# A change to a kernel

A Trainium2 kernel in raw Bass. Each change is traced through the code before it is run; then its result is given, and at the end why.

## The inputs

From the reference program:

~~~python
D_MODEL = 1024
BATCH = 1
SEQ = 256
DEPTH = 1
DEC_BATCH = 8
DEC_SEQ = 8
PAST_LEN = 2048
PAGE_SIZE = 128
D_CONF = D_MODEL
CONF_KERNEL = 31
D_SSM = D_MODEL
SSM_HEAD_DIM = 64
SSM_HEADS = D_SSM // SSM_HEAD_DIM
SSM_GROUPS = 2
SSM_HPG = SSM_HEADS // SSM_GROUPS
SSM_STATE = 128
SSM_CONV = 4
SSD_CHUNK = 128
XBC_DIM = D_SSM + 2 * SSM_GROUPS * SSM_STATE
D_MIX = D_CONF + D_SSM
IN_COLS = 2 * D_CONF + D_SSM + XBC_DIM + SSM_HEADS
MOE_GROUPS = 4
EXPERTS_PER_GROUP = 8
N_EXPERTS = MOE_GROUPS * EXPERTS_PER_GROUP
TOP_K_INNER = 2
D_EXPERT = D_MODEL // 2
EPS = 1e-6
kernel_name = 'hymba_conformer_ssd_hmoe_step'
~~~

The reference program's inputs, by name, type and shape:

~~~text
x_prompt: float32 [1, 256, 1024]
x_sample: float32 [8, 8, 1024]
state_conf_conv: float32 [1, 8, 30, 1024]
state_ssm_conv: float32 [1, 8, 3, 1536]
state_ssm: float32 [1, 8, 16, 64, 128]
ln_mix: float32 [1, 1024]
w_in: float32 [1, 1024, 4624]
conf_dw_w: float32 [1, 31, 1024]
conf_dw_b: float32 [1, 1024]
conf_ln_g: float32 [1, 1024]
conf_ln_b: float32 [1, 1024]
ssm_conv_w: float32 [1, 4, 1536]
ssm_conv_b: float32 [1, 1536]
ssm_dt_bias: float32 [1, 16]
ssm_a_log: float32 [1, 16]
ssm_d: float32 [1, 16]
ssm_norm_g: float32 [1, 1024]
w_out: float32 [1, 2048, 1024]
ln_ffn: float32 [1, 1024]
router_group_w: float32 [1, 1024, 4]
router_group_b: float32 [1, 4]
router_expert_w: float32 [1, 4, 1024, 8]
router_expert_b: float32 [1, 4, 8]
expert_w_gate: float32 [1, 32, 1024, 512]
expert_w_up: float32 [1, 32, 1024, 512]
expert_w_down: float32 [1, 32, 512, 1024]
ln_final: float32 [1024]
~~~

## The kernel

This version passes the check below. Parts that the changes do not touch are left out, as marked.

~~~python
from contextlib import ExitStack
import concourse.bass as bass
from concourse import mybir
ALU = mybir.AluOpType
ACT = mybir.ActivationFunctionType
AX = mybir.AxisListType
F32 = mybir.dt.float32
I32 = mybir.dt.int32
P = 128
D = 1024
KD = D // P
TP = 256
NB, TB = 8, 8
TS = NB * TB
T = TP + TS
TILES = [(0, 128), (128, 128), (256, 64)]
NC = D // P
KW = 31
HIST = KW - 1
SW = 4
SH = SW - 1
H, HD, NS, G = 16, 64, 128, 2
XBC = D + 2 * G * NS
XC_N = XBC // P
C_UA, C_UB, C_Z, C_X, C_DT = 0, D, 2 * D, 3 * D, 3 * D + XBC
SEQ_W = HIST + TB
U_W = HIST + TP + NB * SEQ_W
XSEQ_W = SH + TB
X_W = SH + TP + NB * XSEQ_W
# ... lines 30 to 36 left out
R = 6
# ... lines 38 to 41 left out
    units = []
    for i in range(NE // 2):
        units += [(m, 2 * i + j) for j in range(2) for m in range(2)]
        if i:
            units += [(2, 2 * i - 2), (2, 2 * i - 1)]
    return units + [(2, NE - 2), (2, NE - 1)]
# ... lines 48 to 77 stand in the diff
    jobs += [((kind, 0, q), "act") for kind in ("yd", "st") for q in range(2)]
    jobs += [(("xT2",), "dve"), (("bc2",), "dve"), (("ac2",), "act"), (("seg2",), "act")]
    jobs += [(("eb2", g), "act") for g in range(G)]
    jobs += [(("hpT", q), "act") for q in range(2)] + [(("st", 1, q), "dve") for q in range(2)]
    jobs += [(("yo", q), "dve") for q in range(2)] + [(("yd", 1, q), "dve") for q in range(2)]
    jobs += [(("yds", g), "dve") for g in range(G)]
    for b in STATE_ORDER:
        jobs += [(("h0T", b, 0), "act"), (("h0T", b, 1), "dve")]
    jobs += [(("yos",), "dve"), (("yoT",), "dve")]
    for c in range(2):
        jobs += [(("sts", c, q), "dve") for q in range(2)]
    jobs += [((name,), "act") for name in ("rms4", "rms14", "rms", "rms1")]
    for c in range(2, NC):
        jobs += [(("sts", c, q), "dve") for q in range(2)]
    jobs += [(("out", 0, q), "dve") for q in range(2)] + [(("out", 1, 0), "dve")]
    jobs += [(("h2", 0, q), "dve") for q in range(2)] + [(("out", 1, 1), "dve")]
    jobs += [(("h2", 1, q), "dve") for q in range(2)] + [(("outs",), "dve")]
    jobs += [(("lg",), "dve")] + [(("h2", 2, q), "dve") for q in range(2)]
    jobs += [(("lg2",), "dve"), (("rank",), "dve"), (("first",), "dve"), (("slots",), "dve")]
    return jobs
JOBS = bank_jobs()
J = {name: n for n, (name, _) in enumerate(JOBS)}
N_CONV = J[("ac", 0)]
OUT_JOBS = [("out", r, q) for r in range(2) for q in range(2)] + [("outs",)]
def bank_table():
    fixed = {("yos",): 2, ("mean",): 3}
    aside = {J[("mean",)]: [("mean",)], J[("h0T", 0, 0)]: [("yos",)], J[("yoT",)]: OUT_JOBS, J[("h2", 0, 0)]: [("lg",)]}
    until = {name: J[name] + 1 for name in (("yos",), ("lg",))}
    until.update({name: len(JOBS) for name in OUT_JOBS})
    until[("mean",)] = J[("seg", 0, 2)]
    banks, prev, last, held, own = [], [], {}, {}, {}
    b = -1
    for n, (name, _) in enumerate(JOBS):
        for wide in aside.get(n, []):
# ... lines 112 to 114 left out
            own[wide], held[k] = k, until[wide]
            b = k
        if name in own:
# ... lines 118 to 128 left out
def moe_jobs():
    tokens = lambda i: [("tokens", (i, h), "xgt", 2 * i + h + 1) for h in range(2)]
    down = lambda i: [("down", 2 * i + j, "yo", 2 * i + j + 1) for j in range(2)]
    jobs = tokens(0)
    for i in range(NE // 2):
        jobs += [("gate", 2 * i + j, "hid", 2 * i + j + 1) for j in range(2)]
        jobs += tokens(i + 1) if i + 1 < NE // 2 else []
        jobs += down(i - 1) if i else []
        jobs += [("hidden", i, "hidt", i + 1)]
    return jobs + down(NE // 2 - 1)
# ... lines 139 to 144 left out
def build(nc, A, O):
    hn_dram = nc.dram_tensor("hn_scratch", (T, D), F32).ap()
    with ExitStack() as ctx:
        def sb(name, shape, dt=F32):
            return ctx.enter_context(nc.sbuf_tensor(name, shape, dt))
        sems = {}
        def S(name):
            if name not in sems:
                sems[name] = ctx.enter_context(nc.semaphore("s_" + name))
            return sems[name]
        bank = [ctx.enter_context(nc.psum_tensor(f"bank{i}", [P, 512], F32)) for i in range(8)]
        ring = sb("ring", [P, R, UNIT])
        xv = sb("x_v_y", [P, 3 * D + 2 * NC * T])
        xtf, vy = xv[:, 0:3 * D], xv[:, 3 * D:]
        xt = xtf.rearrange("p (r d) -> p r d", r=3)
# ... lines 160 to 169 stand in the diff
        masks = sb("masks", [P, 5 * P])
        tri, later, before, ones = (masks[:, P * i:P * i + P] for i in range(4))
        trib, laterb = (masks[:, 4 * P + TS * i:4 * P + TS * i + TS] for i in range(2))
        bmask = sb("bmask", [P, NB])
        bmask4 = sb("bmask4", [P, NB // 2])
        par = sb("par", [P, NC, N_PAR])
        spar = sb("spar", [P, XC_N, SW + 1])
        lnmix = sb("lnmix", [P, KD])
        lnffn = sb("lnffn", [P, KD])
        dtb = sb("dtb", [P, H])
        alog = sb("alog", [P, H])
        dsk = sb("dsk", [P, NC])
        ssq = sb("ssq", [P, 8])
        rst = sb("rst", [P, 8])
        dtk = sb("dtk", [P, 3, H])
        dta = sb("dta", [P, 3, H])
        sp = sb("sp", [P, 5, 3 * H])
        dte = sb("dte", [P, 2, H])
        dt2 = sb("dt2", [P, 4, H // G])
        u = ra[:, 0:NC * U_W].rearrange("p (c t) -> p c t", c=NC)
        u_seq = u[:, :, HIST + TP:].rearrange("p c (b w) -> p c b w", b=NB)
# ... lines 191 to 215 stand in the diff
        h0t = [ra[:, D * i:D * i + D] for i in range(4)]
        smask = [ring[:, 5, H * P * r:H * P * r + H * P].rearrange("p (h i) -> p h i", h=H) for r in range(2)]
        smask2 = xtf[:, 2304:2816].rearrange("p (h i) -> p h i", h=H // G)
        xw = [ring[:, 4, D * r:D * r + D] for r in range(2)]
        xw2 = xtf[:, 2304:2816]
        cm = ring[:, 4, 2 * D:2 * D + G * 576].rearrange("p (g x) -> p g x", g=G)
# ... lines 222 to 227 left out
        ebd = sp[:, 0:2, :].rearrange("p a b -> p (a b)")[:, 0:TS].rearrange("p (c b) -> p c b", c=NC)
        h0 = [ring[:, (N_MIX + c // 4) % R, D * (c % 4):D * (c % 4) + D].rearrange("p (b n) -> p b n", b=NB)
              for c in range(NC)]
        vsq = yt
        rs = ra[:, 0:2 * T].rearrange("p (g t) -> p g t", g=G)
# ... lines 233 to 235 left out
        xgt = zf[:, 0:D].rearrange("p (k s) -> p k s", k=KD)
        xgt_more = zf[:, 0:512].rearrange("p (k s) -> p k s", k=KD)
        hidt = xcx[:, 4096:4608].rearrange("p (k s) -> p k s", k=4)
        hidt_more = xcx[:, 4096:4352].rearrange("p (k s) -> p k s", k=4)
# ... lines 240 to 242 left out
        yo = zf[:, D:2 * D]
        yo_more = [zf[0:CAP, 512:1024], zf[0:CAP, 2048:2560]]
        wr = zf[:, 2048:2048 + KD * 36].rearrange("p (k n) -> p k n", k=KD)
        rbias = zf[:, 2336:2372]
# ... lines 247 to 297 left out
        def wait(eng, sem, value):
            if isinstance(value, int) and value <= 0:
                return
            eng.wait_ge(sem, value)
        def wait_apart(eng, sem, value):
            eng.wait_ge(S("ident"), 1)
            eng.wait_ge(sem, value)
        filled = S("filled")
        free = {"act": S("act_read"), "dve": S("dve_read")}
        def take(pe, *name):
            n = J[name]
            if PREV[n] is not None:
                pe.wait_ge(free[JOBS[PREV[n]][1]], RANK[PREV[n]] + 1)
            return bank[BANK[n]]
        def got(eng, *name):
            eng.wait_ge(filled, J[name] + 1)
            return bank[BANK[J[name]]]
# ... lines 315 to 317 left out
        def after_read(eng, *name):
            eng.wait_ge(*read_of(name))
        ring_in = [S(f"ring_in{s}") for s in range(R)]
        def landed(eng, unit):
            n = UNITS.index(unit)
            eng.wait_ge(ring_in[n % R], 16 * (n // R + 1))
# ... lines 324 to 339 left out
        w_in = A["w_in"][0].rearrange("(p k) c -> p k c", k=KD)
# ... lines 341 to 346 left out
        def _(sp_):
            def load_x(r, sem):
                t0, n = TILES[r]
                src = A["x_prompt"][0, t0:t0 + n, :] if r < 2 else A["x_sample"].rearrange("b t d -> (b t) d")
                sp_.dma_start(xt[0:n, r, :], src).then_inc(sem, 16)
# ... lines 352 to 358 left out
            def slot_free(n):
                if n >= R:
                    old = UNITS[n - R]
                    if old == "o3":
                        sp_.wait_ge(filled, J[("outs",)] + 1)
                    elif old[0] == "o":
                        sp_.wait_ge(S("wo_used"), int(old[1]) + 1)
                    else:
                        sp_.wait_ge(filled, J[last[old]] + 1)
            def load_unit(n):
# ... lines 369 to 371 left out
                else:
                    c0 = col[kind] + 512 * i
                    dst, src = ring[:, n % R, :].rearrange("p (k c) -> p k c", k=KD), w_in[:, :, c0:c0 + 512]
                sp_.dma_start(dst, src).then_inc(ring_in[n % R], 16)
# ... lines 376 to 393 left out
            def load_states(half):
                slot_free(N_MIX + half)
                for c in range(4 * half, 4 * half + 4):
                    sp_.dma_start(h0[c], pair(A["state_ssm"], c)).then_inc(S(f"h0_in{half}"), 16)
            load_states(0)
            sp_.wait_ge(filled, J[("seg", 1, 3)] + 1)
            load_unit(n_o0 + 2)
            sp_.wait_ge(S("x_out"), 16 * (1 + SH))
# ... lines 402 to 407 left out
            sp_.wait_ge(filled, J[("yos",)] + 1)
# ... lines 409 to 414 left out
            for c in range(NC):
                sp_.wait_ge(S("h0_new"), c + 1)
                sp_.dma_start(pair(O["new_ssm_sample"], c), h0[c]).then_inc(S(f"h0_out{c // 4}"), 16)
# ... lines 418 to 426 left out
            sp_.wait_ge(filled, J[("sts", NC - 1, 1)] + 1)
# ... lines 428 to 434 left out
            sp_.wait_ge(filled, J[("lg2",)] + 1)
# ... lines 436 to 480 left out
            sp_.dma_start(few[:, 0:512], y_few[0:TS, :]).then_inc(S("y_out"), 16)
# ... lines 482 to 484 left out
        def _(pool):
            own = [0]
            def link(ins):
                own[0] += 1
                ins.then_inc(S("pool_own"), 1)
                pool.wait_ge(S("pool_own"), own[0])
# ... lines 491 to 493 left out
            for m in (ident, before, later):
# ... lines 495 to 497 left out
            pool.memset(u[:, :, 0:HIST], 0.0)
            link(pool.memset(xb[:, :, 0:SH], 0.0))
            sel = lambda o, pat, op, fill, base, cm: pool.affine_select(
                out=o, in_=o, compare_op=op, fill=fill, base=base, pattern=pat, channel_multiplier=cm)
            sel(ident[:, :], [[-1, P]], ALU.not_equal, 1.0, 0, 1).then_inc(S("ident"), 1)
# ... lines 503 to 505 left out
            sel(trib[0:TS, :], [[1, TS]], ALU.is_ge, 0.0, 0, -1)
            link(sel(laterb[0:TS, :], [[-1, TS]], ALU.is_gt, 0.0, 0, 1))
            for m in (trib, laterb):
                v = m[0:TS, :].rearrange("p (b i) -> p b i", b=NB)
                link(sel(v, [[-TB, NB], [0, TB]], ALU.is_ge, 0.0, 0, 1))
                link(sel(v, [[TB, NB], [0, TB]], ALU.is_ge, 0.0, TB - 1, -1))
            link(sel(bmask[0:TS, :], [[-TB, NB]], ALU.is_ge, 0.0, 0, 1))
            link(sel(bmask[0:TS, :], [[TB, NB]], ALU.is_ge, 0.0, TB - 1, -1))
            for m in (trib, laterb, bmask):
                link(pool.tensor_copy(m[TS:P, :], m[0:TS, :]))
            link(pool.tensor_tensor(bmask4[:, :], bmask[:, 0:4], bmask[:, 4:8], ALU.add))
            pool.memset(dtk[:, :, :], 0.0).then_inc(S("consts"), 1)
            w4 = lambda w, k, n: bc(w[:, 0:n, k:k + 1].unsqueeze(3), [P, n, NB, TB])
            acc = xtf[:, 512:1024].rearrange("p (c b t) -> p c b t", c=NC, b=NB)
            tmp4 = tmp[:, 0:NC * TS].rearrange("p (c b t) -> p c b t", c=NC, b=NB)
            def gate(c):
# ... lines 522 to 529 stand in the diff
                    pool.wait_ge(*read_of(("cst", 1, 1)))
                    link(pool.tensor_tensor(acc, u_seq[:, :, :, 0:TB], w4(par, 0, NC), ALU.mult))
                    return link(pool.tensor_tensor(acc, acc, w4(par, R_DWB, NC), ALU.add))
                link(pool.tensor_tensor(tmp4, u_seq[:, :, :, k:k + TB], w4(par, k, NC), ALU.mult))
                if k < KW - 1:
                    return link(pool.tensor_tensor(acc, acc, tmp4, ALU.add))
                pool.wait_ge(filled, J[("us", 1)] + 1)
                out = vv[:, :, TP:T].rearrange("p c (b t) -> p c b t", b=NB)
# ... lines 538 to 544 left out
            assert k <= HIST - TB + 1
            pool.wait_ge(S("glu"), NC)
            for k in range(k, KW):
                tap(k)
            pool.wait_ge(filled, J[("in", "x", 3)] + 1)
            link(pool.memset(cm, 0.0))
            pool.wait_ge(S("dta"), 1)
            pool.tensor_tensor(smask2, bc(laterb[:, :].unsqueeze(1), [P, H // G, TS]),
                               bc(dta2.unsqueeze(2), [P, H // G, TS]), ALU.mult).then_inc(S("smask2"), 1)
            pool.wait_ge(filled, J[("in", "x", 7)] + 1)
            for r in range(2):
# ... lines 556 to 562 stand in the diff
            pool.wait_ge(S("u_out"), 16 * (1 + NB))
            link(pool.tensor_tensor(acc, xb_seq[:, :, :, 0:TB], w4(spar, 0, XC_N), ALU.mult))
            link(pool.tensor_tensor(acc, acc, w4(spar, SW, XC_N), ALU.add))
            for k in range(1, SW):
                link(pool.tensor_tensor(tmp4, xb_seq[:, :, :, k:k + TB], w4(spar, k, XC_N), ALU.mult))
                ins = pool.tensor_tensor(acc, acc, tmp4, ALU.add)
                if k < SW - 1:
# ... lines 570 to 573 left out
            for r in range(2):
                pool.wait_ge(S("dte"), r + 1)
                after_read(pool, "xT", r, 1)
                pool.tensor_tensor(xw[r].rearrange("p (h c) -> p h c", h=H),
                                   xdt[r].rearrange("p (h c) -> p h c", h=H),
                                   bc(dte[:, r, :].unsqueeze(2), [P, H, HD]), ALU.mult).then_inc(S("xw"), 1)
                if r == 0:
                    pool.wait_ge(S("xact_s"), 1)
                    diag = cm.rearrange("p g (b w) -> p g b w", w=TB * NB + TB)[:, :, :, 0:TB]
                    pool.tensor_copy(diag, xc[:, NC + G:NC + 2 * G, TP:T].rearrange("p g (b t) -> p g b t", b=NB))\
# ... lines 584 to 604 left out
            pool.wait_ge(filled, J[("outs",)] + 1)
# ... lines 606 to 610 left out
            for i in range(NE // 2):
                wait(pool, S("xg_T"), 2 * i)
# ... lines 613 to 638 left out
        def _(pe):
            pe.wait_ge(S("ident"), 1)
            for r, (t0, n) in enumerate(TILES):
                pe.wait_ge(S("xn"), r + 1)
                for q in range(2):
                    pt = take(pe, "xt", r, q)
                    for k in range(4):
                        ins = pe.transpose(pt[:, P * k:P * k + n], xt[0:n, r, 4 * q + k:D:KD], ident[0:n, 0:n])
                    ins.then_inc(filled, 1)
            pe.wait_ge(*read_of(("xt", 2, 1)))
            def project(name, unit, c):
                pt = take(pe, *name)
                if unit is None:
                    w, m = wdt, H
                else:
                    w, m = landed(pe, unit).rearrange("p (k c) -> p k c", k=KD)[:, :, P * c:P * c + P], P
                for k in range(KD):
                    ins = pe.matmul(pt[0:m, 0:T], w[:, k, :], ht[:, k, :], start=k == 0, stop=k == KD - 1)
                ins.then_inc(filled, 1)
# ... lines 658 to 671 stand in the diff
                        pt = take(pe, "cst", h, q)
                        for c in range(4):
                            cc = 4 * q + c
                            ins = pe.transpose(pt[:, 120 * c:120 * c + 120], cstate[h][:, P * cc:P * cc + P],
# ... lines 676 to 710 stand in the diff
                for i, chunk in enumerate(chunks):
                    j = 32 * (i % 4)
                    ins = pe.matmul(pt[j:j + 32, 0:T], ones[:, 0:32], chunk, start=i < 4, stop=i >= len(chunks) - 4)
                ins.then_inc(filled, 1)
            def total(name, quarters):
                after_read(pe, name + "4")
                pe.matmul(take(pe, name)[:, 0:T], ones[:, :], quarters, start=True, stop=True).then_inc(filled, 1)
            def z_tile(c):
                project(("in", "z", c), f"z{c // 4}", c % 4)
            def scan_x(r):
                tt = toks(r)
                for q in range(2):
                    pe.wait_ge(S("xact"), q + 1)
                    pt = take(pe, "xT", r, q)
                    for k in range(4):
                        ins = pe.transpose(pt[:, P * k:P * k + P], xc[:, 4 * q + k, tt], ident[:, :])
                    ins.then_inc(filled, 1)
            def scan_a(r):
                tt = toks(r)
                pe.wait_ge(S("xact"), 3)
                pt = take(pe, "bc", r)
                for g in range(G):
                    pe.transpose(pt[:, P * g:P * g + P], xc[:, NC + g, tt], ident[:, :])
                for g in range(G):
                    ins = pe.matmul(pt[:, 256 + P * g:256 + P * g + P], xc[:, NC + g, tt], xc[:, NC + G + g, tt],
# ... lines 736 to 738 left out
                pt = take(pe, "ac", r)
                pe.matmul(pt[:, 0:H], later[:, :], dta[:, r, :], start=True, stop=True).then_inc(filled, 1)
                pe.wait_ge(S("smask"), r + 1)
                for q in range(4):
                    pt = take(pe, "seg", r, q)
# ... lines 744 to 758 left out
            def scan_states(r):
                pe.wait_ge(S("xw"), r + 1)
                for q in range(2):
                    pt = take(pe, "st", r, q)
# ... lines 763 to 767 left out
            half = lambda g: slice(TS * g, TS * g + TS)
            tt2 = slice(TP, T)
            def scan_sample():
                pe.wait_ge(S("xact_s"), 1)
                pt = take(pe, "xT2")
                for k in range(4):
                    ins = pe.transpose(pt[:, P * k:P * k + P], xcs[:, P * k:P * k + P], ident[:, :])
                ins.then_inc(filled, 1)
                pt = take(pe, "bc2")
                pe.transpose(pt[:, 0:P], xcs[:, 4 * P:5 * P], ident[:, :])
                for g in range(G):
                    ins = pe.matmul(pt[half(g), P:P + TS], xc[:, NC + g, tt2], xc[:, NC + G + g, tt2],
                                    start=True, stop=True)
                ins.then_inc(filled, 1)
                pt = take(pe, "ac2")
                for g in range(G):
                    pe.matmul(pt[half(g), 0:8], trib[half(g), :], dta2[half(g), :], start=True, stop=True)
                    ins = pe.matmul(pt[half(g), 8:16], laterb[half(g), :], dta2[half(g), :], start=True, stop=True)
                ins.then_inc(filled, 1)
                pe.wait_ge(S("smask2"), 1)
                pt = take(pe, "seg2")
                for k in range(8):
                    for g in range(G):
                        ins = pe.matmul(pt[half(g), TS * k:TS * k + TS], smask2[half(g), k, :], trib[half(g), :],
                                        start=True, stop=True)
                ins.then_inc(filled, 1)
                for g in range(G):
                    pt = take(pe, "eb2", g)
                    for k in range(8):
                        ins = pe.matmul(pt[64 * (k % 2):64 * (k % 2) + 64, NB * (k // 2):NB * (k // 2) + NB],
                                        bc(dta2[half(g), k:k + 1], [TS, HD]), bmask[half(g), :],
                                        start=True, stop=True)
                    ins.then_inc(filled, 1)
            z_tile(0)
# ... lines 802 to 815 stand in the diff
            pe.wait_ge(S("conv_s"), 1)
            chunk_sums("mean4", [vv[:, c, :] for c in range(NC)])
            z_tile(3)
            total("mean", lnr)
            z_tile(4)
            scan_x(0)
            z_tile(5)
            scan_a(0)
            z_tile(6)
# ... lines 825 to 828 left out
            for q in range(2):
                pt = take(pe, "eb", q)
# ... lines 831 to 837 left out
            z_tile(7)
# ... lines 839 to 842 left out
            for q in range(2):
                pt = take(pe, "hpT", q)
                for k in range(4):
                    ins = pe.transpose(pt[:, P * k:P * k + P], hp[:, 4 * q + k, :], ident[:, :])
# ... lines 847 to 849 left out
            for q in range(2):
                pt = take(pe, "yo", q)
                for k in range(4):
                    ins = pe.matmul(pt[:, P * k:P * k + P], hpt[:, 4 * q + k, :], xc[:, NC + G + q, toks(1)],
# ... lines 854 to 875 left out
            for i in range(NB // 2):
                for b in STATE_ORDER[2 * i + 2:2 * i + 4]:
                    states_T(b)
                for g in range(G):
                    for j in range(2):
                        b = STATE_ORDER[2 * i + j]
                        after_read(pe, "h0T", b, g)
                        rows, c0 = TS * g + 32 * j, TS * b + 32 * j
# ... lines 884 to 886 left out
                ins.then_inc(S("yos_b") if i < NB // 2 - 1 else filled, 1)
# ... lines 888 to 963 left out
            logits(take(pe, "lg2"), 2).then_inc(filled, 1)
# ... lines 965 to 1002 left out
            slot_values(take(pe, "slots")).then_inc(filled, 1)
# ... lines 1004 to 1042 left out
            def down_half(to, x, wd, q):
                for k in range(4):
                    for h in range(2):
                        c0 = D * k + 512 * q + 256 * h
# ... lines 1047 to 1131 left out
        def _(act):
            act.wait_ge(S("eps"), 1)
            act.activation(rst[:, 7:8], ssq[:, 7:8], ACT.Sqrt)
            for r, (t0, n) in enumerate(TILES):
                act.wait_ge(S(f"x_in{r}"), 16)
                act.activation(yf[0:n, D:2 * D], xt[0:n, r, :], ACT.Square, accum_out=ssq[0:n, r:r + 1])\
                    .then_inc(S("sq"), 1)
# ... lines 1139 to 1144 stand in the diff
            ld(alog[:, :], row("ssm_a_log", H))
            for hh in range(2):
                ld(dsk[64 * hh:64 * hh + 64, :], A["ssm_d"][0:1, hh:H:2].to_broadcast([HD, NC]))
# ... lines 1148 to 1166 stand in the diff
                    for c in range(4):
# ... lines 1168 to 1201 stand in the diff
                    act.wait_ge(S("dt_abs"), 1)
# ... lines 1203 to 1216 stand in the diff
            def scan_a(r):
                act.activation(dte[:, r, :], got(act, "ac", r)[:, 0:H], ACT.Exp).then_inc(free["act"], 1)
                after_read(act, "ac", r)
                act.sem_inc(S("dte"), 1)
                for q in range(4):
                    act.activation(seg[r][:, 4 * q:4 * q + 4, :], c4(got(act, "seg", r, q)), ACT.Exp)\
                        .then_inc(free["act"], 1)
            def quarters(name, dst):
# ... lines 1225 to 1239 stand in the diff
            act.wait_ge(S("xconv_s"), 1)
            act.activation(xcs[:, 0:4 * P].rearrange("p (k g t) -> p k g t", k=4, g=G),
                           xc[:, 0:NC, TP:T].rearrange("p (g k) t -> p k g t", g=G), ACT.Silu)
            act.activation(xcs[:, 4 * P:5 * P].rearrange("p (g t) -> p g t", g=G), xc[:, NC:NC + G, TP:T], ACT.Silu)\
# ... lines 1244 to 1254 stand in the diff
            act.activation(vsq, vv[:, :, :], ACT.Square).then_inc(S("vsq"), 1)
            z_tile(6, ACT.Copy)
            quarters("var4", lnr)
            scan_a(1)
            for q in range(2):
# ... lines 1260 to 1262 left out
            z_tile(7, ACT.Copy)
            for q in range(2):
                act.activation(yt[:, 4 * q:4 * q + 4, toks(0)], c4(got(act, "yd", 0, q)), ACT.Copy)\
                    .then_inc(free["act"], 1)
            for q in range(2):
                act.activation(hp[:, 4 * q:4 * q + 4, :], c4(got(act, "st", 0, q)), ACT.Copy).then_inc(free["act"], 1)
# ... lines 1269 to 1273 left out
            for g in range(G):
# ... lines 1275 to 1277 left out
            for q in range(2):
                act.activation(hpt[:, 4 * q:4 * q + 4, :], c4(got(act, "hpT", q)), ACT.Copy).then_inc(free["act"], 1)
            after_read(act, "in", "z", 7)
            act.activation(zz[:, 6:8, :], zz[:, 6:8, :], ACT.Silu).then_inc(S("z_done"), 1)
            act.wait_ge(S("v_norm"), 1)
            def v_silu(c):
                act.activation(vv[:, c, :], vv[:, c, :], ACT.Silu, scale=par[:, c, R_LNG:R_LNG + 1],
                               bias=par[:, c, R_LNB:R_LNB + 1]).then_inc(S("v_done"), 1)
            for c in range(4):
                v_silu(c)
            for c, b in enumerate(STATE_ORDER):
# ... lines 1289 to 1291 left out
                act.activation(h0t[c % 4][:, 0:512], pt[:, :], ACT.Copy).then_inc(free["act"], 1)
# ... lines 1293 to 1324 left out
            def silu(e):
                b = e % 2
                act.wait_ge(S("gu_done"), e + 1)
                wait(act, S("hid"), e - 1)
                act.activation(sil[b], job_bank("gate", e)[0:CAP, :], ACT.Silu).then_inc(S("sil"), 1)
# ... lines 1330 to 1336 left out
            for i in range(NE // 2):
# ... lines 1338 to 1343 left out
                wait(act, S("dn_done"), 2 * i)
# ... lines 1345 to 1347 left out
            with act.If(over > CAP):
                with act.Fori(0, MAXPASS - 1) as q:
                    with act.Fori(0, NE) as e:
                        n = q * NE + e
                        act.wait_ge(S("sl_gu"), n + 1)
                        act.activation(sil[0], b_gu[0:CAP, :], ACT.Silu).then_inc(S("sl_sil"), 1)
# ... lines 1354 to 1382 left out
            act.wait_ge(S("u_out"), 16 * (1 + NB))
        @block.vector
        def _(dve):
            own = [0]
            def link(ins):
                own[0] += 1
                ins.then_inc(S("dve_own"), 1)
                dve.wait_ge(S("dve_own"), own[0])
# ... lines 1391 to 1413 left out
            def conv(src, dst, w, bias_row, taps, chunks, ready, sem, step, between=None):
                n = 0
                for c0 in range(0, chunks, 2):
# ... lines 1417 to 1419 left out
                    for k in range(taps):
                        for c in (c0, c0 + 1):
                            v, acc = src[:, c, k:k + TP], bank[6 + c % 2][:, 0:TP]
                            o = acc if k < taps - 1 else dst[:, c, 0:TP]
                            if k == 0:
                                wait(dve, sem, c - 1)
                                ins = dve.tensor_scalar(o, v, w[:, c, 0:1], w[:, c, bias_row:bias_row + 1],
                                                        ALU.mult, ALU.add)
                            else:
                                dve.wait_ge(step, n if k == taps - 1 and c > c0 else n - 1)
# ... lines 1430 to 1435 left out
            d48 = dtk[:, :, :].rearrange("p r h -> p (r h)")
            def softplus(c0):
                if c0 == 4:
                    after_read(dve, "dtT")
                    dve.wait_ge(S("ssm_in"), 16 * 5)
                    dve.wait_ge(S("consts"), 1)
                    link(tt_(dtk[:, :, :], dtk[:, :, :], bc(dtb[:, :].unsqueeze(1), [P, 3, H]), ALU.add))
                    stt(sp[:, 0, :], d48, -1.0, d48, ALU.mult, ALU.max).then_inc(S("dt_abs"), 1)
                if c0 != 6:
                    return
                dve.wait_ge(S("dt_exp"), 1)
                poly = bank[6][:, 2 * TP - 3 * H:2 * TP]
# ... lines 1448 to 1456 left out
                link(stt(d48, poly, 2.0, sp[:, 4, :], ALU.mult, ALU.add))
                link(stt(dta[:, :, :], dtk[:, :, :], -1.0, bc(alog[:, :].unsqueeze(1), [P, 3, H]),
                         ALU.mult, ALU.mult))
                for dst, src in ((dtk2, dtk), (dta2, dta)):
                    for g in range(G):
# ... lines 1462 to 1468 stand in the diff
            conv(xb, xc, spar, SW, SW, XC_N, lambda c: after_read(dve, "in", "x", c), S("xconv"), S("xtap"))
            pt = got(dve, "mean")
            stt(vv[:, :, :], bc(pt[:, 0:T].unsqueeze(1), [P, NC, T]), -1.0 / D, vv[:, :, :], ALU.mult, ALU.add)\
                .then_inc(free["dve"], 1)
            after_read(dve, "mean")
            dve.sem_inc(S("v_mean"), 1)
            c4 = lambda t: t[:, :].rearrange("p (c i) -> p c i", c=4)
            def scan_in(r):
                for q in range(2):
                    pt = got(dve, "xT", r, q)
                    tt_(xdt[r][:, 512 * q:512 * q + 512].rearrange("p (h c) -> p h c", h=8),
                        pt[:, :].rearrange("p (h c) -> p h c", h=8),
                        bc(dtk[:, r, 8 * q:8 * q + 8].unsqueeze(2), [P, 8, HD]), ALU.mult).then_inc(free["dve"], 1)
                pt = got(dve, "bc", r)
                dve.tensor_copy(bt[r], pt[:, 0:G * NS])
                tt_(cbm[r], pt[:, 256:512].rearrange("p (g i) -> p g i", g=G),
                    bc(tri[:, :].unsqueeze(1), [P, G, P]), ALU.mult).then_inc(free["dve"], 1)
            def scan_mul(r):
                after_read(dve, "bc", r)
                for q in range(4):
                    after_read(dve, "seg", r, q)
                    v = seg[r][:, 4 * q:4 * q + 4, :]
                    ins = tt_(v, v, bc(cbm[r][:, q // 2:q // 2 + 1, :], [P, 4, P]), ALU.mult)
                ins.then_inc(S("mdone"), 1)
            dve.wait_ge(S("xs_moved"), 1)
# ... lines 1494 to 1500 left out
            tt_(vv[:, :, :], vv[:, :, :], bc(lnr.unsqueeze(1), [P, NC, T]), ALU.mult).then_inc(S("v_norm"), 1)
# ... lines 1502 to 1506 left out
            tt_(cbm2, pt[:, P:P + TS], trib[:, :], ALU.mult).then_inc(free["dve"], 1)
            after_read(dve, "bc2")
            after_read(dve, "seg2")
            tt_(seg2, seg2, bc(cbm2.unsqueeze(1), [P, 8, TS]), ALU.mult).then_inc(S("mdone"), 1)
# ... lines 1511 to 1544 left out
            tt_(v, v, pt[:, :].rearrange("p (k g t) -> p g k t", k=4, g=G), ALU.add).then_inc(free["dve"], 1)
# ... lines 1546 to 1712 left out
            for i in range(NE // 2):
                wait(dve, S("hid_T"), i)
# ... lines 1715 to 1721 left out
                wait(dve, S("added"), i - 1)
# ... lines 1723 to 1786 left out
    arrays, ins, outs = {}, {}, {}
# ... lines 1788 to 1790 left out
        ins[name] = nc.dram_tensor(f"in_{name}", a.shape, mybir.dt.from_np(a.dtype), kind="ExternalInput").ap()
# ... lines 1792 to 1796 left out
~~~

## The check

Each version is built for the chip and then run in the instruction-level simulator with its race detector on. The run must end, and the outputs must be finite and agree with the reference within bounds. A version can fail by a data race, a semaphore race, a deadlock, NaN or inf, wrong values, a read of memory that it has not written, or a refusal by the build. The simulator fills memory that was never written with NaN and refuses most reads of bytes that still belong to an earlier tile.

## Change 1, to the kernel above

~~~diff
--- before.py
+++ after.py
@@ -48,30 +48,31 @@
 EXPERT = expert_units()
 E_AT = {unit: j for j, unit in enumerate(EXPERT)}
 R_DWB, R_LNG, R_LNB, R_NG, N_PAR = KW, KW + 1, KW + 2, KW + 3, KW + 4
+N_SPAR = SW + 1 + NB * SH
 STATE_ORDER = [b + NB // 2 * j for b in range(NB // 2) for j in range(2)]
 def bank_jobs():
     jobs = [(("xt", r, q), "dve") for r in range(3) for q in range(2)]
     for half in range(2):
-        own = range(4 * half, 4 * half + 4)
-        jobs += [(("in", "b", c), "act") for c in own]
+        for c0 in (4 * half, 4 * half + 2):
+            jobs += [(("in", b, c), "act") for b in "ba" for c in (c0, c0 + 1)]
+            if c0 == 0:
+                jobs += [(("par",), "act"), (("spar",), "act")]
+                jobs += [(("cst", h, q), "act") for h in range(2) for q in range(2)]
         if half == 0:
-            jobs += [(("par",), "act"), (("spar",), "act")]
-            jobs += [(("cst", h, q), "act") for h in range(2) for q in range(2)]
-        jobs += [(("in", "a", c), "act") for c in own]
-    jobs += [(("in", "dt", 0), "act")]
+            jobs += [(("in", "dt", 0), "act")]
+        else:
+            jobs += [(("dtT",), "act")]
     for c in range(XC_N):
         jobs += [(("in", "x", c), "act")]
-        if c == 0:
-            jobs += [(("dtT",), "act")]
         if c == 1:
-            jobs += [(("ut", q), "act") for q in range(2)] + [(("us", q), "act") for q in range(2)]
+            jobs += [(("us", q), "act") for q in range(2)]
     def z(c):
         return [(("in", "z", c), "act")]
     def scan_a(r):
         own = [(("xT", r, q), "dve") for q in range(2)] + [(("bc", r), "dve"), (("ac", r), "act")]
         return own + [(("seg", r, q), "act") for q in range(4)]
     jobs += z(0) + z(1)
-    jobs += [(("xtail", q), "act") for q in range(3)] + [(("xs", q), "act") for q in range(3)]
+    jobs += [(("xs", q), "act") for q in range(3)]
     jobs += z(2) + [(("mean4",), "act")] + z(3) + [(("mean",), "dve")] + z(4)
     jobs += scan_a(0)[0:2] + z(5) + scan_a(0)[2:] + z(6) + [(("var4",), "act")] + scan_a(1) + [(("eb", q), "act") for q in range(2)]
     jobs += [(("var",), "act")] + z(7)
@@ -160,10 +161,11 @@
         ra = sb("region_a", [P, NC * U_W + KD * T])
         rb = sb("region_b", [P, XC_N * X_W])
         zz = sb("zz", [P, NC, T])
-        xcx = sb("xcx", [P, XC_N * (T + TS)])
+        xcx = sb("xcx", [P, XC_N * (T + SH + TS)])
         vv, yt = (vy[:, NC * T * i:NC * T * i + NC * T].rearrange("p (c t) -> p c t", c=NC) for i in range(2))
         xc = xcx[:, 0:XC_N * T].rearrange("p (c t) -> p c t", c=XC_N)
         xs = xcx[:, XC_N * T:].rearrange("p (c t) -> p c t", c=XC_N)
+        xsf = xcx[:, XC_N * T:]
         flat = lambda t: t[:, :, :].rearrange("p c t -> p (c t)")
         zf, vf, xcf, yf = flat(zz), vy[:, 0:NC * T], xcx[:, 0:XC_N * T], vy[:, NC * T:]
         ident = sb("ident", [P, P])
@@ -191,25 +193,23 @@
         ht = ra[:, NC * U_W:].rearrange("p (k t) -> p k t", k=KD)
         xb = rb[:, :].rearrange("p (c t) -> p c t", c=XC_N)
         xb_seq = xb[:, :, SH + TP:].rearrange("p c (b w) -> p c b w", b=NB)
-        pst, sst, sstate = yf[0:N_PAR, 0:D], zf[0:SW + 1, 0:XBC], vf[0:NB * SH, 0:XBC]
+        sst, sstate, pst = vf[0:SW + 1, 0:XBC], vf[SW + 1:N_SPAR, 0:XBC], vf[N_SPAR:N_SPAR + N_PAR, 0:D]
         cstate = [xcf[0:4 * HIST, D * h:D * h + D] for h in range(2)]
         sig = [yf[:, D + T * b:D + T * b + T] for b in range(4)]
         uac = [xtf[:, 2432 + T * b:2432 + T * b + T] for b in range(2)]
-        usc = vv[:, :, TP:T]
+        usc = xtf[:, 1024:1024 + NC * (HIST + TS)].rearrange("p (c t) -> p c t", c=NC)
         tmp = xtf[:, 0:XC_N * TS]
-        xs_rows = xtf[0:TS, 768:768 + XBC]
+        xs_rows = xtf[0:SH + TS, 768:768 + XBC]
         wdt = xtf[:, 2304:2304 + KD * H].rearrange("p (k h) -> p k h", k=KD)
-        ut_rows, us_rows = xcf[0:HIST, 0:D], xcf[0:TS, D:2 * D]
-        xtail_rows = yf[0:SH, 0:XBC]
-        dtr = yf[0:H, 1600:1600 + T + TS]
+        us_rows = xcf[0:HIST + TS, 0:D]
+        dtr = yf[0:H, 0:T + TS]
         xdt = [ring[:, 0, 2 * D:3 * D], rb[:, D:2 * D]]
         xdt2 = rb[:, 2 * D:2 * D + 512]
         bm = rb[:, 2560:3072].rearrange("p (b n) -> p b n", b=NB // 2)
         bt = [xtf[:, 2816:3072], rb[:, 3072:3328]]
         bt2 = rb[:, 3584:3712]
         cbm2 = rb[:, 3712:3776]
-        cbm = [xs[:, 4 * r:4 * r + 4, :].rearrange("p c t -> p (c t)").rearrange("p (g i) -> p g i", g=G)
-               for r in range(2)]
+        cbm = [xsf[:, G * P * r:G * P * r + G * P].rearrange("p (g i) -> p g i", g=G) for r in range(2)]
         seg = [ra[:, H * P * r:H * P * r + H * P].rearrange("p (h i) -> p h i", h=H) for r in range(2)]
         seg2 = ra[:, 4096:4608].rearrange("p (h i) -> p h i", h=H // G)
         yob = ra[:, 4096:4608]
@@ -522,8 +522,8 @@
                 a_, s_ = uac[c % 2], sig[c % 4]
                 after_read(pool, "in", "a", c)
                 pool.tensor_tensor(u[:, c, HIST:HIST + TP], a_[:, 0:TP], s_[:, 0:TP], ALU.mult)
-                link(pool.tensor_tensor(usc[:, c, :], a_[:, TP:T], s_[:, TP:T], ALU.mult))
-                pool.tensor_copy(u_seq[:, c, :, HIST:], usc[:, c, :].rearrange("p (b t) -> p b t", b=NB))\
+                link(pool.tensor_tensor(usc[:, c, :], a_[:, TP - HIST:T], s_[:, TP - HIST:T], ALU.mult))
+                pool.tensor_copy(u_seq[:, c, :, HIST:], usc[:, c, HIST:].rearrange("p (b t) -> p b t", b=NB))\
                     .then_inc(S("glu"), 1)
             def tap(k):
                 if k == 0:
@@ -556,7 +556,7 @@
                 pool.tensor_tensor(smask[r], bc(later[:, :].unsqueeze(1), [P, H, P]),
                                    bc(dta[:, r, :].unsqueeze(2), [P, H, P]), ALU.mult).then_inc(S("smask"), 1)
             after_read(pool, "in", "x", XC_N - 1)
-            pool.tensor_copy(xb_seq[:, :, :, SH:], xs[:, :, :].rearrange("p c (b t) -> p c b t", b=NB))                .then_inc(S("xs_moved"), 1)
+            pool.tensor_copy(xb_seq[:, :, :, SH:], xs[:, :, SH:].rearrange("p c (b t) -> p c b t", b=NB))                .then_inc(S("xs_moved"), 1)
             pool.wait_ge(S("xs_moved"), 1)
             acc = xc[:, :, TP:T].rearrange("p c (b t) -> p c b t", b=NB)
             tmp4 = tmp.rearrange("p (c b t) -> p c b t", c=XC_N, b=NB)
@@ -658,14 +658,14 @@
             def parameters_T():
                 pe.wait_ge(S("par_in"), 16 * 10)
                 pt = take(pe, "par")
+                n = N_SPAR + N_PAR
                 for c in range(NC):
-                    ins = pe.transpose(pt[:, N_PAR * c:N_PAR * (c + 1)], pst[:, P * c:P * c + P],
-                                       ident[0:N_PAR, 0:N_PAR])
+                    ins = pe.transpose(pt[:, n * c:n * c + n], vf[0:n, P * c:P * c + P], ident[0:n, 0:n])
                 ins.then_inc(filled, 1)
                 pt = take(pe, "spar")
-                for c in range(XC_N):
-                    pe.transpose(pt[:, 5 * c:5 * c + 5], sst[:, P * c:P * c + P], ident[0:5, 0:5])
-                    ins = pe.transpose(pt[:, 60 + 24 * c:84 + 24 * c], sstate[:, P * c:P * c + P], ident[0:24, 0:24])
+                n = N_SPAR
+                for c in range(XC_N - NC):
+                    ins = pe.transpose(pt[:, n * c:n * c + n], vf[0:n, P * (NC + c):P * (NC + c) + P], ident[0:n, 0:n])
                 ins.then_inc(filled, 1)
                 for h in range(2):
                     for q in range(2):
@@ -676,35 +676,29 @@
                                                ident[0:120, 0:120])
                         ins.then_inc(filled, 1)
             for half in range(2):
-                for c in range(4 * half, 4 * half + 4):
-                    project(("in", "b", c), f"ub{half}", c % 4)
+                for c0 in (4 * half, 4 * half + 2):
+                    for b in "ba":
+                        for c in (c0, c0 + 1):
+                            project(("in", b, c), f"u{b}{half}", c % 4)
+                    if c0 == 0:
+                        parameters_T()
                 if half == 0:
-                    parameters_T()
-                for c in range(4 * half, 4 * half + 4):
-                    project(("in", "a", c), f"ua{half}", c % 4)
-            pe.wait_ge(S("wdt_in"), 16)
-            project(("in", "dt", 0), None, 0)
+                    pe.wait_ge(S("wdt_in"), 16)
+                    project(("in", "dt", 0), None, 0)
+            after_read(pe, "in", "dt", 0)
+            pt = take(pe, "dtT")
+            for r in range(2):
+                pe.transpose(pt[:, H * r:H * r + H], dtr[:, P * r:P * r + P], ident[0:H, 0:H])
+            ins = pe.transpose(pt[:, 2 * H:3 * H], dtr[:, TP:TP + P], ident[0:H, 0:H])
+            ins.then_inc(filled, 1)
             for c in range(XC_N):
                 project(("in", "x", c), f"x{c // 4}", c % 4)
-                if c == 0:
-                    after_read(pe, "in", "dt", 0)
-                    pt = take(pe, "dtT")
-                    for r in range(2):
-                        pe.transpose(pt[:, H * r:H * r + H], dtr[:, P * r:P * r + P], ident[0:H, 0:H])
-                    ins = pe.transpose(pt[:, 2 * H:3 * H], dtr[:, TP:TP + P], ident[0:H, 0:H])
-                    ins.then_inc(filled, 1)
                 if c == 1:
                     pe.wait_ge(S("glu"), NC)
                     for q in range(2):
-                        pt = take(pe, "ut", q)
-                        for k in range(4):
-                            ins = pe.transpose(pt[0:HIST, P * k:P * k + P], u[:, 4 * q + k, TP:TP + HIST],
-                                               ident[:, :])
-                        ins.then_inc(filled, 1)
-                    for q in range(2):
                         pt = take(pe, "us", q)
                         for k in range(4):
-                            ins = pe.transpose(pt[0:TS, P * k:P * k + P], usc[:, 4 * q + k, :], ident[:, :])
+                            ins = pe.transpose(pt[0:HIST + TS, P * k:P * k + P], usc[:, 4 * q + k, :], ident[:, :])
                         ins.then_inc(filled, 1)
             def chunk_sums(name, chunks):
                 pt = take(pe, name)
@@ -802,14 +796,9 @@
             z_tile(1)
             after_read(pe, "in", "x", XC_N - 1)
             for q in range(3):
-                pt = take(pe, "xtail", q)
-                for k in range(4):
-                    ins = pe.transpose(pt[0:SH, P * k:P * k + P], xb[:, 4 * q + k, TP:TP + SH], ident[:, :])
-                ins.then_inc(filled, 1)
-            for q in range(3):
                 pt = take(pe, "xs", q)
                 for k in range(4):
-                    ins = pe.transpose(pt[0:TS, P * k:P * k + P], xs[:, 4 * q + k, :], ident[:, :])
+                    ins = pe.transpose(pt[0:SH + TS, P * k:P * k + P], xs[:, 4 * q + k, :], ident[:, :])
                 ins.then_inc(filled, 1)
             z_tile(2)
             pe.wait_ge(S("conv"), NC)
@@ -1139,6 +1128,7 @@
                 act.wait_ge(S("sq"), r + 1)
                 act.activation(rst[:, r:r + 1], ssq[:, r:r + 1], ACT.Sqrt, scale=1.0 / D, bias=ssq[:, 7:8])\
                     .then_inc(S("rt"), 1)
+            act.wait_ge(ring_in[0], 16)
             ld = lambda dst, src: act.dma_start(dst, src).then_inc(S("ssm_in"), 16)
             row = lambda name, n: A[name][0:1, :].to_broadcast([P, n])
             ld(dtb[:, :], row("ssm_dt_bias", H))
@@ -1148,19 +1138,32 @@
             ld(lnffn[:, :], A["ln_ffn"].rearrange("a (p k) -> (a p) k", k=KD))
             act.dma_start(O["new_conf_conv_sample"][0, :, 0:HIST - TB, :], A["state_conf_conv"][0, :, TB:HIST, :])\
                 .then_inc(S("keep_out"), 16)
-            for c in range(4):
-                pt = got(act, "in", "b", c)
-                act.activation(sig[c], pt[:, 0:T], ACT.Sigmoid).then_inc(free["act"], 1)
+            def glu_parts(c0):
+                for c in (c0, c0 + 1):
+                    pt = got(act, "in", "b", c)
+                    wait(act, S("glu"), c - 3)
+                    act.activation(sig[c % 4], pt[:, 0:T], ACT.Sigmoid).then_inc(free["act"], 1)
+                for c in (c0, c0 + 1):
+                    pt = got(act, "in", "a", c)
+                    wait(act, S("glu"), c - 1)
+                    act.activation(uac[c % 2], pt[:, 0:T], ACT.Copy).then_inc(free["act"], 1)
+            act.wait_ge(filled, J[("xt", 2, 1)] + 1)
+            act.dma_start(wdt, w_in[:, :, C_DT:C_DT + H]).then_inc(S("wdt_in"), 16)
+            glu_parts(0)
             pt = got(act, "par")
-            act.activation(par[:, :, :].rearrange("p c r -> p (c r)"), pt[:, 0:NC * N_PAR], ACT.Copy)\
-                .then_inc(free["act"], 1)
+            v = pt[:, :].rearrange("p (c r) -> p c r", c=NC)
+            act.activation(par[:, :, :], v[:, :, N_SPAR:], ACT.Copy).then_inc(S("par"), 1)
+            act.wait_ge(S("consts"), 1)
+            def state_cols(v, c0, n):
+                act.activation(spar[:, c0:c0 + n, :], v[:, :, 0:SW + 1], ACT.Copy)
+                for c in range(n):
+                    ins = act.activation(xb_seq[:, c0 + c, :, 0:SH],
+                                         v[:, c, SW + 1:N_SPAR].rearrange("p (b t) -> p b t", b=NB), ACT.Copy)
+                ins.then_inc(free["act"], 1)
+            state_cols(v, 0, NC)
             pt = got(act, "spar")
-            act.activation(spar[:, :, :].rearrange("p c r -> p (c r)"), pt[:, 0:60], ACT.Copy)
-            act.wait_ge(S("consts"), 1)
-            for c in range(XC_N):
-                ins = act.activation(xb_seq[:, c, :, 0:SH],
-                                     pt[:, 60 + 24 * c:84 + 24 * c].rearrange("p (b t) -> p b t", b=NB), ACT.Copy)
-            ins.then_inc(free["act"], 1)
+            n = XC_N - NC
+            state_cols(pt[:, 0:N_SPAR * n].rearrange("p (c r) -> p c r", c=n), NC, n)
             for h in range(2):
                 for q in range(2):
                     pt = got(act, "cst", h, q)
@@ -1168,34 +1171,23 @@
                         ins = act.activation(u_seq[:, 4 * q + c, 4 * h:4 * h + 4, 0:HIST],
                                              pt[:, 120 * c:120 * c + 120].rearrange("p (b t) -> p b t", b=4), ACT.Copy)
                     ins.then_inc(free["act"], 1)
-            act.dma_start(wdt, w_in[:, :, C_DT:C_DT + H]).then_inc(S("wdt_in"), 16)
-            for half in range(2):
-                if half:
-                    for c in range(4, 8):
-                        pt = got(act, "in", "b", c)
-                        act.wait_ge(S("glu"), c - 3)
-                        act.activation(sig[c % 4], pt[:, 0:T], ACT.Sigmoid).then_inc(free["act"], 1)
-                for c in range(4 * half, 4 * half + 4):
-                    pt = got(act, "in", "a", c)
-                    if c >= 2:
-                        act.wait_ge(S("glu"), c - 1)
-                    act.activation(uac[c % 2], pt[:, 0:T], ACT.Copy).then_inc(free["act"], 1)
+            glu_parts(2)
             pt = got(act, "in", "dt", 0)
-            act.wait_ge(S("glu"), NC)
             act.activation(dtr[:, 0:T], pt[0:H, 0:T], ACT.Copy)
             act.activation(dtr[:, T:T + TS], pt[0:H, TP:T], ACT.Copy).then_inc(free["act"], 1)
+            glu_parts(4)
+            glu_parts(6)
+            pt = got(act, "dtT")
+            for r in range(3):
+                ins = act.activation(dtk[:, r, :], pt[:, H * r:H * r + H], ACT.Copy)
+            ins.then_inc(free["act"], 1)
             def rows_out(dst, pt, q):
                 act.activation(dst[:, 512 * q:512 * q + 512], pt[0:dst.shape[0], :], ACT.Copy)\
                     .then_inc(free["act"], 1)
             for c in range(XC_N):
                 pt = got(act, "in", "x", c)
                 act.activation(xb[:, c, SH:SH + TP], pt[:, 0:TP], ACT.Copy)
-                act.activation(xs[:, c, :], pt[:, TP:T], ACT.Copy).then_inc(free["act"], 1)
-                if c == 0:
-                    pt = got(act, "dtT")
-                    for r in range(3):
-                        ins = act.activation(dtk[:, r, :], pt[:, H * r:H * r + H], ACT.Copy)
-                    ins.then_inc(free["act"], 1)
+                act.activation(xs[:, c, :], pt[:, TP - SH:T], ACT.Copy).then_inc(free["act"], 1)
                 if c == 3:
                     act.wait_ge(S("ssm_in"), 16 * 5)
                     act.activation(alog[:, :], alog[:, :], ACT.Exp)
@@ -1203,14 +1195,12 @@
                     act.activation(sp[:, 1, :], sp[:, 0, :], ACT.Exp, scale=-1.0).then_inc(S("dt_exp"), 1)
                 if c == 1:
                     for q in range(2):
-                        rows_out(ut_rows, got(act, "ut", q), q)
-                    for q in range(2):
                         rows_out(us_rows, got(act, "us", q), q)
                     after_read(act, "us", 1)
-                    act.dma_start(O["new_conf_conv_prompt"][0, 0], ut_rows).then_inc(S("u_out"), 16)
+                    act.dma_start(O["new_conf_conv_prompt"][0, 0], us_rows[0:HIST, :]).then_inc(S("u_out"), 16)
                     for b in range(NB):
                         act.dma_start(O["new_conf_conv_sample"][0, b, HIST - TB:HIST, :],
-                                      us_rows[TB * b:TB * b + TB, :]).then_inc(S("u_out"), 16)
+                                      us_rows[HIST + TB * b:HIST + TB * b + TB, :]).then_inc(S("u_out"), 16)
             def z_tile(c, func):
                 act.activation(zz[:, c, :], got(act, "in", "z", c)[:, 0:T], func).then_inc(free["act"], 1)
             c4 = lambda t: t[:, :].rearrange("p (c i) -> p c i", c=4)
@@ -1225,15 +1215,13 @@
                 act.activation(dst, got(act, name)[:, 0:T], ACT.Copy, scale=1.0 / 32).then_inc(free["act"], 1)
             z_tile(0, ACT.Silu)
             z_tile(1, ACT.Silu)
-            for q in range(3):
-                rows_out(xtail_rows, got(act, "xtail", q), q)
             act.wait_ge(S("conv_s"), 1)
             for q in range(3):
                 rows_out(xs_rows, got(act, "xs", q), q)
             after_read(act, "xs", 2)
-            act.dma_start(O["new_ssm_conv_prompt"][0, 0], xtail_rows).then_inc(S("x_out"), 16)
+            act.dma_start(O["new_ssm_conv_prompt"][0, 0], xs_rows[0:SH, :]).then_inc(S("x_out"), 16)
             for t in range(SH):
-                act.dma_start(O["new_ssm_conv_sample"][0, :, t, :], xs_rows[TB - SH + t:TS:TB, :])\
+                act.dma_start(O["new_ssm_conv_sample"][0, :, t, :], xs_rows[TB + t:SH + TS:TB, :])\
                     .then_inc(S("x_out"), 16)
             z_tile(2, ACT.Silu)
             quarters("mean4", lnr)
@@ -1244,11 +1232,16 @@
                 .then_inc(S("xcs"), 1)
             act.wait_ge(S("xcs"), 1)
             act.activation(xc[:, :, TP:T], xc[:, :, TP:T], ACT.Silu).then_inc(S("xact_s"), 1)
-            for q in range(3):
-                z_tile(3 + q, ACT.Silu)
+            def x_silu(q):
                 act.wait_ge(S("xconv"), 4 * q + 4)
                 v = xc[:, 4 * q:4 * q + 4, 0:TP]
                 act.activation(v, v, ACT.Silu).then_inc(S("xact"), 1)
+            x_silu(0)
+            z_tile(3, ACT.Silu)
+            x_silu(1)
+            z_tile(4, ACT.Silu)
+            x_silu(2)
+            z_tile(5, ACT.Silu)
             scan_a(0)
             act.wait_ge(S("x_out"), 16 * (1 + SH))
             act.wait_ge(S("v_mean"), 1)
@@ -1462,7 +1455,7 @@
                         rows = slice(TS * g, TS * g + TS)
                         ins = dve.tensor_copy(dst[rows, :], src[rows, 2, 8 * g:8 * g + 8])
                 ins.then_inc(S("dta"), 1)
-            after_read(dve, "par")
+            dve.wait_ge(S("par"), 1)
             conv(u, vv, par, R_DWB, KW, NC, lambda c: dve.wait_ge(S("glu"), c + 1), S("conv"), S("tap"), softplus)
             dve.wait_ge(S("u_out"), 16 * (1 + NB))
             dve.wait_ge(S("conv"), NC)
~~~

### Trace

1. Hunks in order.
   - `N_SPAR` = 4+1+24 = 29. `bank_jobs` interleaves b/a in pairs, moves `par`, `spar`, `cst`, `dt`, `dtT`, and drops `ut` and `xtail`.
   - `xcx` grows from 4608 to 12*387 = 4644 columns; `xsf` is added.
   - Views change: `sst` and `pst` move into `vf`, where `sstate` shifts rows; `usc` into `xtf`; `us_rows`, `xs_rows`, `dtr`, `cbm`.
   - Pool: `gate` writes 94 columns of `usc`; the `xs` copy skips SH.
   - PE: merged parameter transposes, new projection order, earlier `dtT`, wider `us` and `xs`, no `xtail`.
   - Act: a `ring_in[0]` wait before the `ld` DMAs, early `wdt` DMA, `glu_parts`, semaphore `par`, `state_cols`, row outputs from merged rows, `x_silu` moved.
   - DVE: waits `S("par")` instead of the read of `par`.

2. Job order against read order. `take` trusts RANK, so each engine must release banks in JOBS order. JOBS: b0 b1 a0 a1, par, spar, four cst, b2 b3 a2 a3, dt, b4 b5 a4 a5, b6 b7 a6 a7, dtT, x0, x1, us0, us1, x2… Act: `glu_parts(0)`, par, spar, cst, `glu_parts(2)`, dt, `glu_parts(4)`, `glu_parts(6)`, dtT, then x with `us` at c == 1. PE fills in the same order. Does par release once? The `par` activation increments `S("par")`; the last op of `state_cols(v, 0, NC)` increments `free["act"]` once, and the second call does so for spar. Later: z0 z1 xs0..2 z2 mean4 z3 z4 z5 on both sides. The counts agree.

3. Semaphore loop act/pool. For c=0,1 the waits are non-positive and `wait` returns. c=2: sigmoid at -1, copy at glu ≥ 1, which gate(0) supplies after a0. c=4: `sig[0]` needs glu ≥ 1, so gate(0) has read it; `uac[0]` needs glu ≥ 3, covering gate(2). c=7: `sig[3]` at 4, `uac[1]` at 6. Can a pool tap block a gate that act needs? `tap(0)` waits for the `cst 1 1` read, which act reaches straight after a1, with no glu wait before it. The gate/tap interleave lines are left out, but every printed tap wait before the final k is satisfied without later glu values.

4. `wdt` DMA. PE waits `wdt_in` before dt; act issues the DMA before `glu_parts(0)`, so no cycle. Its bytes `xtf` 2304:2432 lie in `xt` row 2; `filled ≥ J[("xt", 2, 1)] + 1` follows the last transpose. `uac` starts at 2432 and `usc` ends at 1024+752 = 1776, so neither touches it.

5. `ring_in[0]` wait. Could unit 6 meet the threshold 16? Unit 6 is loaded only after `slot_free`, hence after PE used unit 0 past its own wait for 16. The wait is unambiguous. The only printed consumers of `ssm_in` are far later. SP's opening lines are left out, and none printed makes unit 0 depend on act.

6. Parameter rows. `vf[0:64]` holds 5+24+35 = 64 rows. Par: eight transposes of [64,128] fill 512 fp32 columns, exactly one bank. Spar: four of 29 columns, 116. Are all rows written? Columns 0:1024 have all three tensors; 1024:1536 have only rows 0:29, and the second loop reads only `vf[0:29, …]`. The loads go by these names before `par_in` 160; their lines are left out, but the names and count stand. Identity slices are 64 and 29 square, operands start at partition 0. The `v` slices match: 0:5 weights, 5:29 states as b=8, t=3, and 29:64 parameters.

7. DVE overwriting `vf`. After `S("par")`, conv writes `vv` chunks 0 and 1, columns 0:256 and 320:576. Could spar transposes still read there? They read 1024:1536. Chunk 3 starts at 960 and needs glu ≥ 4, therefore a3, which PE fills after spar; the Trainium skill's tensor engine page says MATMULs complete in program order. Par transposes precede `S("par")`. This closes.

8. `usc` in `xtf` 1024:1776. `xt` row 1 is dead once a0 was read. Pool `acc` is 512:1024, `tmp4` is 0:512: disjoint. Width: `a_[:, 226:320]` is 94 columns; `usc[:, c, HIST:]` is 64, matching `u_seq`. The multiply is linked before the copy, and PE waits `glu ≥ NC`. `xs_rows` 768:2304 overlaps both `usc` and `acc`; act writes it after `conv_s`, whose last tap waits for `us 1` filled. Closed by `act.wait_ge(S("conv_s"), 1)`.

9. `dtr` in `yf` 0:384. The dropped `glu ≥ NC` wait protected `sig`. `sig` covers 1024:2304, so no overlap remains; `pst` left this region. Act's square scratch is 1024:2048. `vsq` overwrites it only long after dtT.

10. `us_rows` in `xcf[0:94, 0:1024]` replaces `cstate[0]`. Act writes it after reading all cst banks. DVE and pool conv into `xc` both wait for `u_out` 16*9, and DMA count is 1+8. Rows 0:30 are tokens 226..255; the sample begins at row 30.

11. `xs` columns are `pt[:, 253:320]`, 67 wide. Sample slice for t=0: rows 8,16,…,64; for t=2: 10,…,66, eight each; old row 5+t plus 3 agrees. `x_out` stays 1+3. Pool takes `xs[:, :, SH:]`, 64 wide. `cbm` takes 512 of 804 columns of `xsf`, after PE's `xs` transposes and `xs_moved`.

12. `x_silu(0)` before z3. Act now holds z3's bank until xconv ≥ 4. DVE conv of `xb` needs only x reads, its own steps and `u_out`; `mean` comes after it. PE may wait for z3's bank before `mean`, but DVE does not need `mean` for xconv. `x_silu(2)` needs 12, same reasoning. PE's z5 follows `scan_x(0)`, which needs xact ≥ 2, and both silus precede act's z5 read. No cycle.

13. softplus. At c0 = 4 DVE waits for the dtT read; act reaches it with pool gates alone. At x3 act waits `dt_abs`, needing DVE chunks 0..3 and dtT. At c0 = 6 `dt_exp` follows. `consts` comes from pool's opening, which waits on none of these. No cycle.

14. Space. With UNIT = 4096: ring 24576, xv 8192, ra 7280, rb 4164, zz 2560, xcx 4644, ident and masks group 780, par and spar 340, lnmix through rst 72, dtk through dt2 400. Sum 53008 words = 212032 bytes, against about 212,800. The growth is 144 bytes; about 800 remain before any tensor in the left-out lines. Those decide this point and stay open.

15. Correction to step 2's scope: bank numbers shift because of dropped jobs, but `PREV` and `RANK` are recomputed, and `mean` is pinned to bank 3. Parts of `bank_table` are left out; nothing printed contradicts it.

16. Weighing. No fault was found. The riskiest new access is DVE writing `vv` over parameter rows on the earlier `S("par")`; it closes by disjoint columns and the glu wait in `lambda c: dve.wait_ge(S("glu"), c + 1)`. The residual risk is the narrow space margin and the unseen load lines. The forecast is a pass.

Verdict before the run: it passes the check (chance of passing: 82 in 100).

### Result

The version passed the check.

## Why change 1 passed

A near version failed with a data race:

~~~text
RaceCondition: Single-core race (core 0)
WRITE(x_v_y) without proper synchronization with prior op READ(x_v_y) which is PE instruction #17, but this WRITE is only synchronized with PE instructions through #0. The current op is SDMA packets on HWDGE queue of Activation (qActDynamicHW) engines 0,1,2,3,4,5,6,7,8,9,10,11,12,13,14,15 (#6 on engine 0).
Prior Instruction I-789 :  PE Matmult wait:S[s_xn]>=3 out=[dt.float32@bank4_set:[[512, 128], [1, 64]]] in=[dt.float32@ident_set:[[128, 64], [1, 64]], dt.float32@x_v_y_set+2048:[[8192, 64], [8, 128]]] start_tensor_calc=True stop_tensor_calc=True is_transpose=True tile_size=(64, 128) tile_position=(0, 0) 
[cut]
~~~

From that version to this one:

~~~diff
--- before.py
+++ after.py
@@ -1148,4 +1148,5 @@
                     wait(act, S("glu"), c - 1)
                     act.activation(uac[c % 2], pt[:, 0:T], ACT.Copy).then_inc(free["act"], 1)
+            act.wait_ge(filled, J[("xt", 2, 1)] + 1)
             act.dma_start(wdt, w_in[:, :, C_DT:C_DT + H]).then_inc(S("wdt_in"), 16)
             glu_parts(0)
~~~

The place most easily broken is the early `wdt` DMA. `wdt` is `xtf` columns 2304:2432, inside `xt` row 2 (2048:3072), which PE still transposes. In the earlier kernel the same DMA stood after the `cst` reads, and their `got` waits on `filled` already implied that the `xt` transposes were done. The change moves it ahead of `glu_parts(0)`, where act has passed only `sq`, `x_in`, `ring_in[0]` and similar waits, none of which covers those PE reads.

`act.wait_ge(filled, J[("xt", 2, 1)] + 1)` supplies the order. J is 5, so the wait is for 6. The increment sits on the last transpose of row 2, and the Trainium skill's tensor engine page says matmuls finish in program order, so all row reads are over.

The near version lacks only this line. Its message names a queue of Activation writing `x_v_y`, ordered with PE only through #0, against PE #17, which reads from column 2048 with step 8 and count 128, up to column 3064, across 2304:2432. The message does not print the destination, but the differing line identifies it as the `wdt` load. The rule, that a DMA overwriting bytes needs proper synchronization with the prior read of them, is the message's. For the other moves, the `S("par")` split holds because the later `spar` transposes read columns 1024:1536 only, and conv first writes there with chunk 3 (960:1216), whose wait for `glu` 4 needs a3, which PE fills after `spar`.

The trace in hindsight. The forecast was right. Step 4 decided it: it placed `wdt` in `xt` row 2 and quoted the wait that follows the last transpose, exactly the line the near version lacks. Step 16 ranked the `S("par")` access as the riskiest; its closing reasons hold. Steps 3, 5, 6, 14 and 15 leaned on left-out lines (the gate/tap interleave, SP's opening, the parameter loads, UNIT and the unseen tensors, parts of `bank_table`); step 14's 53008 words, 212032 bytes, recount correctly. The pass settles the space and load doubts for this build and the simulator only; a chip run was not run.

To carry over. When a DMA is moved earlier into a buffer that aliases another, list the waits it used to stand behind, and check that a wait on the last reader of the aliased bytes still precedes it on the issuing engine.
